# Two-layer transformer trunk with delta-rule, attention, spatial-gating and feed-forward mixing

A Trainium2 kernel in Tile, and a series of changes to it. Each change is traced through the code, then its result is given.

The kernel keeps 256 tokens of width 2048 in `xres` and runs two mixing layers, each followed by a gated feed-forward. Every `proj_a` or `proj_b` call streams weights through `st`, splits them into `hi` and `lo` float32r parts on ScalarE and VectorE, and accumulates on TensorE into one of two `acc` tiles in PSUM. In the first layer, four `quarter` generators (a chunked delta rule) and two groups of `rope` and `attention` generators sit in the queue `side`; each `tick` inside a projection steps only `side[0]`, so their instructions interleave with the projections. Buffers are tagged slots (`RA`, `RB`, `AT`, `H`, `TR`, `sk` and others) that are given out at first write in code order per tag and returned after the last reader. Semaphores between engines are generated from these reads and writes, so a wrong slot budget appears as a circle of waits.

## The inputs

The reference program's inputs, by name, type and shape:

~~~text
x: float32 [1, 256, 2048]
mix_norm: float32 [2, 2048]
ffn_norm: float32 [2, 2048]
ffn_w_gate: float32 [2, 2048, 5632]
ffn_w_up: float32 [2, 2048, 5632]
ffn_w_down: float32 [2, 5632, 2048]
ev_w_in: float32 [1, 2048, 6432]
ev_mu: float32 [1, 3360]
ev_w0: float32 [1, 1024]
ev_w_dec_up: float32 [1, 64, 1024]
ev_a0: float32 [1, 1024]
ev_w_a_up: float32 [1, 64, 1024]
ev_w_g_up: float32 [1, 160, 1024]
ev_k_k: float32 [1, 1024]
ev_k_a: float32 [1, 1024]
ev_r_k: float32 [1, 16, 64]
ev_lnx_w: float32 [1, 1024]
ev_lnx_b: float32 [1, 1024]
ev_lam_q1: float32 [1, 64]
ev_lam_k1: float32 [1, 64]
ev_lam_q2: float32 [1, 64]
ev_lam_k2: float32 [1, 64]
ev_subln_g: float32 [1, 128]
ev_w_out: float32 [1, 2048, 2048]
od_w_in: float32 [1, 2048, 4096]
od_ln_g: float32 [1, 2048]
od_ln_b: float32 [1, 2048]
od_w_s: float32 [1, 16, 128, 128]
od_b_s: float32 [1, 16, 128]
od_w_out: float32 [1, 2048, 2048]
final_norm: float32 [2048]
~~~

## The kernel

This version passes the check below.

~~~python
import math
from collections import deque
from contextlib import ExitStack
import concourse.bass as bass
import concourse.tile as tile
from concourse import mybir
from concourse._compat import with_exitstack
F32 = mybir.dt.float32
F32R = mybir.dt.float32r
AF = mybir.ActivationFunctionType
ALU = mybir.AluOpType
AX = mybir.AxisListType
PSUM = bass.MemoryType.PSUM
D = 2048
KT = 16
HID = 5632
C = 1024
EPS = 1e-6
LAMBDA_INIT = 0.8 - 0.6 * math.exp(-0.3 * 0)
CDEC = math.exp(-0.5)
RATE = 2.0
NSK = 7
VEC = {}
_n = 0
for _name, _w in (("mix0", 16), ("ffn0", 16), ("mix1", 16), ("ffn1", 16), ("mu", 27), ("w0", 8), ("a0", 8),
                  ("k_k", 8), ("k_a", 8), ("r_k", 8), ("lnx_w", 8), ("lnx_b", 8), ("subln", 1)):
    VEC[_name] = (_n, _w)
    _n += _w
NVEC = _n
CON = {}
_n = 0
for _name, _w in (("ident", 128), ("ones", 128), ("b64", 128), ("sel", 8), ("exp", 256)):
    CON[_name] = (0, _n, _w)
    _n += _w
NC0 = _n
_n = 0
for _name, _w in (("bDT", 128), ("bOT", 128), ("bS", 128), ("bI", 128), ("mDT", 64), ("id64", 64)):
    CON[_name] = (1, _n, _w)
    _n += _w
CON["amask"] = (2, 0, 128)
CON["tri"] = (2, 128, 128)
CON["cos"] = (2, 256, 128)
CON["sin"] = (2, 384, 128)
CON_AT = {1: (0, 640), 2: (640, 512)}
NC1 = 1152
@with_exitstack
def trunk_kernel(
    ctx: ExitStack,
    tc: tile.TileContext,
    x: bass.AP,
    w_in: bass.AP,
    w_out: bass.AP,
    w_gate: bass.AP,
    w_up: bass.AP,
    w_down: bass.AP,
    od_in: bass.AP,
    od_out: bass.AP,
    w_s: bass.AP,
    b_s: bass.AP,
    vec: bass.AP,
    w_da: bass.AP,
    w_g: bass.AP,
    lam: bass.AP,
    rows: bass.AP,
    con0: bass.AP,
    con1: bass.AP,
    out: bass.AP,
):
    nc = tc.nc
    V, S, T, G = nc.vector, nc.scalar, nc.tensor, nc.gpsimd
    cpool = ctx.enter_context(tc.tile_pool(name="cpool", bufs=1))
    wpool = ctx.enter_context(tc.tile_pool(name="wpool", bufs=4))
    pool = ctx.enter_context(tc.tile_pool(name="pool", bufs=1))
    ps_acc = ctx.enter_context(tc.tile_pool(name="ps_acc", bufs=2, space=PSUM))
    ps_sm = ctx.enter_context(tc.tile_pool(name="ps_sm", bufs=4, space=PSUM))
    uid = [0]
    def nm(s):
        uid[0] += 1
        return f"{s}_{uid[0]}"
    NB = {"H": 24, "RA": 9, "RB": 15, "AT": 10}
    def slot(tag, dtype=F32):
        return pool.tile([128, 512], dtype, tag=tag, name=nm(tag), bufs=NB[tag])
    def temp(tag, bufs, shape=(128, 512)):
        return pool.tile(list(shape), F32, tag=tag, name=nm(tag), bufs=bufs)
    def small(shape, tag, bufs=2):
        return pool.tile(list(shape), F32, tag=tag, name=nm(tag), bufs=bufs)
    def sm():
        return ps_sm.tile([128, 512], F32, tag="sm", name=nm("sm"))
    def bc(ap, axis, n):
        a = ap.unsqueeze(axis)
        shape = list(a.shape)
        shape[axis] = n
        return a.to_broadcast(shape)
    def r3(ap, k):
        return ap.rearrange("p (k f) -> p k f", k=k)
    xres = cpool.tile([128, 2, D], F32, name="xres")
    vc = cpool.tile([128, NVEC], F32, name="vc")
    c0 = cpool.tile([128, NC0], F32, name="c0")
    def vcol(name, j=0):
        o, _ = VEC[name]
        return vc[:, o + j : o + j + 1]
    nc.scalar.dma_start(c0, con0)
    nc.scalar.dma_start(vc, vec)
    xv = x.rearrange("(t p) d -> p t d", p=128)
    for n in range(4):
        eng = nc.sync if n % 2 == 0 else nc.scalar
        eng.dma_start(xres[:, :, 512 * n : 512 * n + 512], xv[:, :, 512 * n : 512 * n + 512])
    ident = c0[:, CON["ident"][1] : CON["ident"][1] + 128]
    ones = c0[:, CON["ones"][1] : CON["ones"][1] + 128]
    ctile = {0: c0}
    def load_consts(which, tag):
        for i in which:
            o, w = CON_AT[i]
            ctile[i] = slot(tag)[:, :w] if tag else small([128, w], f"con{i}", 1)
            nc.scalar.dma_start(ctile[i], con1[:, o : o + w])
    def cc(name):
        i, o, w = CON[name]
        return ctile[i][:, o : o + w]
    def wchunk(src, nk, ncol):
        st = wpool.tile([128, 1024], F32, tag="st", name=nm("st"), bufs=3)
        n = nk * ncol
        nc.sync.dma_start(r3(st[:, :n], nk), src.rearrange("(k p) c -> p k c", p=128))
        parts = []
        for h in range(2):
            hi = wpool.tile([128, 512], F32R, tag="hi", name=nm("hi"), bufs=5)
            lo = wpool.tile([128, 512], F32R, tag="lo", name=nm("lo"), bufs=5)
            half = st[:, h * n // 2 : (h + 1) * n // 2]
            S.copy(hi[:, : n // 2], half)
            V.tensor_sub(lo[:, : n // 2], half, hi[:, : n // 2])
            for k in range(nk // 2):
                parts.append((hi[:, k * ncol : (k + 1) * ncol], lo[:, k * ncol : (k + 1) * ncol]))
        return parts
    side = deque()
    credit = [0.0, 1.0]
    def advance():
        while side:
            try:
                next(side[0])
                return
            except StopIteration:
                side.popleft()
    def tick():
        credit[0] += credit[1]
        while credit[0] >= 1.0:
            credit[0] -= 1.0
            advance()
    def finish(gen):
        while gen in side:
            advance()
    def add_side(gen):
        side.append(gen)
        return gen
    def split(dst, src):
        S.copy(dst[:, 0:256], src)
        V.tensor_sub(dst[:, 256:512], src, dst[:, 0:256])
    def proj_a(w, col, ncol, act):
        nmt = ncol // 128
        acc = ps_acc.tile([128, 2, 512], F32, tag="acc", name=nm("acc"))
        last = KT - 1
        for ch in range(KT // 4):
            parts = wchunk(w[512 * ch : 512 * ch + 512, col : col + ncol], 4, ncol)
            for k, (hi, lo) in enumerate(parts):
                kt = 4 * ch + k
                for m in range(nmt):
                    ms = slice(128 * m, 128 * m + 128)
                    if kt < last:
                        T.matmul(acc[:, m, :], hi[:, ms], act[kt], start=kt == 0, stop=False)
                        T.matmul(acc[:, m, 0:256], lo[:, ms], act[kt][:, 0:256], start=False, stop=False)
                    else:
                        T.matmul(acc[:, m, 0:256], lo[:, ms], act[kt][:, 0:256], start=False, stop=False)
                        T.matmul(acc[:, m, :], hi[:, ms], act[kt], start=False, stop=True)
                if k % 2:
                    tick()
        return acc
    def comb_a(acc, nmt, rb, dst):
        tmp = temp("TA", 2)
        t3 = r3(tmp, 2)[:, :nmt]
        S.copy(t3, acc[:, :nmt, 256:512])
        V.tensor_add(dst, acc[:, :nmt, 0:256], t3)
        V.tensor_mul(dst, dst, bc(rb, 1, nmt))
    def proj_b(w, row, col, acts):
        acc = ps_acc.tile([128, 2, 512], F32, tag="acc", name=nm("acc"))
        nk = len(acts)
        for ch in range(nk // 2):
            r = row + 256 * ch
            for k, (hi, lo) in enumerate(wchunk(w[r : r + 256, col : col + 512], 2, 512)):
                a = acts[2 * ch + k]
                first, last = ch == 0 and k == 0, ch == nk // 2 - 1 and k == 1
                for t in range(2):
                    xh = a[:, 128 * t : 128 * t + 128]
                    xl = a[:, 256 + 128 * t : 256 + 128 * t + 128]
                    T.matmul(acc[:, t, :], xh, hi, start=first, stop=False)
                    T.matmul(acc[:, t, :], xh, lo, start=False, stop=False)
                    T.matmul(acc[:, t, :], xl, hi, start=False, stop=last)
                tick()
        return acc
    class Norm:
        def __init__(self, gain=None):
            self.gain = gain
            self.ss = small([128, 8], "ss")
            self.act = [slot("H", F32R) for _ in range(KT)] if gain else None
        def chunk(self, n):
            cs = slice(512 * n, 512 * n + 512)
            for t in range(2):
                junk = temp("TA", 2)
                S.activation(junk, xres[:, t, cs], AF.Square, accum_out=self.ss[:, 4 * t + n : 4 * t + n + 1])
            if self.gain is None:
                return
            for h in range(2):
                p = r3(sm(), 2)
                for k in range(2):
                    kt = 4 * n + 2 * h + k
                    for t in range(2):
                        T.transpose(p[:, k, 128 * t : 128 * t + 128], xres[:, t, 128 * kt : 128 * kt + 128], ident)
                for k in range(2):
                    kt = 4 * n + 2 * h + k
                    g = vcol(self.gain, kt)
                    S.activation(self.act[kt][:, 0:256], p[:, k, :], AF.Copy, scale=g)
                    V.scalar_tensor_tensor(self.act[kt][:, 256:512], p[:, k, :], g, self.act[kt][:, 0:256], op0=ALU.mult, op1=ALU.subtract)
        def end(self, row=True):
            s2 = small([128, 2], "s2")
            V.tensor_reduce(s2, r3(self.ss, 2), axis=AX.X, op=ALU.add)
            V.tensor_scalar(s2, s2, 1.0 / D, EPS, op0=ALU.mult, op1=ALU.add)
            S.activation(s2, s2, AF.Sqrt)
            self.rstd = small([128, 2], "rstd")
            V.reciprocal(self.rstd, s2)
            if not row:
                return
            dg = temp("TR", 5, (128, 256))
            p = sm()
            for t in range(2):
                V.tensor_scalar_mul(dg[:, 128 * t : 128 * t + 128], ident, self.rstd[:, t : t + 1])
                T.matmul(p[:, 128 * t : 128 * t + 128], ones, dg[:, 128 * t : 128 * t + 128], start=True, stop=True)
            self.rb = small([128, 256], "rb", 1)
            S.copy(self.rb, p[:, 0:256])
    def add_x(acc, n):
        for t in range(2):
            xs = xres[:, t, 512 * n : 512 * n + 512]
            V.tensor_add(xs, acc[:, t, :], xs)
    def out_proj(w, segs, acts, norm):
        for i, (k0, k1) in enumerate(segs):
            for n in range(4):
                acc = proj_b(w, 128 * k0, 512 * n, acts[k0:k1])
                add_x(acc, n)
                if norm is not None and i == len(segs) - 1:
                    norm.chunk(n)
    def ffn(layer, norm, nxt):
        hf = []
        tags = ["RA"] * NB["RA"] + ["RB"] * NB["RB"] + ["AT"] * NB["AT"] + ["H"] * (NB["H"] - KT) + ["QQ"] * 2
        for mp in range(HID // 256):
            ag = proj_a(w_gate[layer], 256 * mp, 256, norm.act)
            au = proj_a(w_up[layer], 256 * mp, 256, norm.act)
            g = temp("TR", 5)
            comb_a(ag, 2, norm.rb, r3(g, 2))
            S.activation(g, g, AF.Silu)
            u = temp("TR", 5)
            comb_a(au, 2, norm.rb, r3(u, 2))
            V.tensor_mul(u, u, g)
            for k in range(2):
                tag = tags[2 * mp + k]
                if tag == "QQ":
                    if k == 0:
                        qq = pool.tile([128, 1024], F32R, tag="QQ", name=nm("QQ"), bufs=1)
                    h = qq[:, 512 * k : 512 * k + 512]
                else:
                    h = slot(tag, F32R)
                split(h, u[:, 256 * k : 256 * k + 256])
                hf.append(h)
        nx = nxt()
        out_proj(w_down[layer], [(0, HID // 128)], hf, nx)
        return nx
    norm = Norm("mix0")
    for n in range(4):
        norm.chunk(n)
    norm.end()
    act, rb, rstd = norm.act, norm.rb, norm.rstd
    load_consts([1], None)
    load_consts([2], None)
    omu = cpool.tile([128, 27], F32, name="omu")
    mo = VEC["mu"][0]
    V.tensor_scalar(omu, vc[:, mo : mo + 27], -1.0, 1.0, op0=ALU.mult, op1=ALU.add)
    lamt = small([128, 256], "sk", NSK)
    nc.scalar.dma_start(lamt, lam.partition_broadcast(128))
    lamp = small([128, 256], "sk", NSK)[:, 0:128]
    nlam = cpool.tile([128, 1], F32, name="nlam")
    l2 = small([128, 2], "s2")
    l4 = r3(lamt, 4)
    V.tensor_mul(r3(lamp, 2), l4[:, 0:4:2, :], l4[:, 1:4:2, :])
    V.tensor_reduce(l2, r3(lamp, 2), axis=AX.X, op=ALU.add)
    S.activation(l2, l2, AF.Exp)
    V.tensor_sub(nlam, l2[:, 1:2], l2[:, 0:1])
    V.tensor_scalar(nlam, nlam, LAMBDA_INIT, None, op0=ALU.subtract)
    g08 = cpool.tile([128, 1], F32, name="g08")
    V.tensor_scalar(g08, vcol("subln"), 1.0 - LAMBDA_INIT, None, op0=ALU.mult)
    def shifted(acc, nmt, mu_j, dst):
        zb = r3(temp("TA", 2), 2)
        comb_a(acc, nmt, rb, zb[:, :nmt, :])
        for j in range(nmt):
            S.activation(dst[:, j, :], zb[:, j, :], AF.Copy, scale=omu[:, mu_j + j : mu_j + j + 1])
            V.scalar_tensor_tensor(dst[:, j, 1:256], zb[:, j, 0:255], vcol("mu", mu_j + j), dst[:, j, 1:256], op0=ALU.mult, op1=ALU.add)
    lw = cpool.tile([128, 3, 256], F32, name="lw")
    shifted(proj_a(w_in, 3072, 256, act), 2, 24, lw[:, 0:2, :])
    S.activation(lw[0:64, 0, :], lw[0:64, 0, :], AF.Tanh)
    shifted(proj_a(w_in, 3328, 128, act), 1, 26, lw[:, 2:3, :])
    S.activation(lw[:, 1:3, :], lw[:, 1:3, :], AF.Sigmoid)
    nkk = cpool.tile([128, 8], F32, name="nkk")
    V.tensor_scalar_mul(nkk, vc[:, VEC["k_k"][0] : VEC["k_k"][0] + 8], -1.0)
    y = [None] * KT
    def rkv(q):
        res = []
        for i in range(3):
            t = slot("RA")
            shifted(proj_a(w_in, 1024 * i + 256 * q, 256, act), 2, 8 * i + 2 * q, r3(t, 2))
            res.append(t)
        return res
    def sk():
        return small([128, 256], "sk", NSK)
    def quarter(q, r_, k_, v_):
        j0 = 2 * q
        r2, k2, v2 = (r3(t, 2) for t in (r_, k_, v_))
        wda = sk()
        nc.scalar.dma_start(wda, w_da[:, 256 * q : 256 * q + 256])
        pw, pa = r3(sm(), 2), r3(sm(), 2)
        for j in range(2):
            js = slice(128 * j, 128 * j + 128)
            T.matmul(pw[:, j, :], wda[0:64, js], lw[0:64, 0, :], start=True, stop=True)
            T.matmul(pa[:, j, :], wda[64:128, js], lw[64:128, 0, :], start=True, stop=True)
        sg, a_ = temp("TR", 5), temp("TR", 5)
        for j in range(2):
            S.activation(r3(sg, 2)[:, j, :], pw[:, j, :], AF.Sigmoid, bias=vcol("w0", j0 + j))
            S.activation(r3(a_, 2)[:, j, :], pa[:, j, :], AF.Sigmoid, bias=vcol("a0", j0 + j))
        yield
        cum = temp("TR", 5)
        for c in range(8):
            cs = slice(64 * c, 64 * c + 64)
            V.tensor_tensor_scan(cum[:, cs], ones[:, 0:64], sg[:, cs], 0.0, op0=ALU.mult, op1=ALU.add)
        sq = temp("TR", 5)
        for j in range(2):
            S.activation(r3(sq, 2)[:, j, :], k2[:, j, :], AF.Square, scale=vcol("k_k", j0 + j))
        p = sm()
        for j in range(2):
            T.matmul(p[0:4, 0:256], cc("sel")[:, 4 * j : 4 * j + 4], r3(sq, 2)[:, j, :], start=j == 0, stop=j == 1)
        rn = sk()[0:4, :]
        V.tensor_scalar(rn, p[0:4, 0:256], 1e-24, None, op0=ALU.max)
        S.activation(rn, rn, AF.Sqrt)
        V.reciprocal(rn, rn)
        yield
        pin = temp("TR", 5)
        S.activation(pin, cum, AF.Exp, scale=-CDEC)
        pinv = temp("TR", 5)
        S.activation(pinv, cum, AF.Exp, scale=CDEC)
        pl = small([128, 8], "pl", 2)
        V.tensor_copy(pl, r3(pin, 8)[:, :, 63])
        qq = pool.tile([128, 1024], F32, tag="QQ", name=nm("QQ"), bufs=1)
        q4 = qq.rearrange("p (u s f) -> p u s f", u=4, s=4)
        V.tensor_mul(r3(qq, 4)[:, :, 64:192], r3(r_, 4), r3(pin, 4))
        yield
        pe = r3(sm(), 2)
        for j in range(2):
            T.matmul(pe[:, j, :], cc("exp")[0:4, 128 * j : 128 * j + 128], rn, start=True, stop=True)
        kk = temp("TR", 5)
        for j in range(2):
            V.scalar_tensor_tensor(r3(kk, 2)[:, j, :], k2[:, j, :], nkk[:, j0 + j : j0 + j + 1], pe[:, j, :], op0=ALU.mult, op1=ALU.mult)
        yield
        bh, kh, bv = (slot("RA") for _ in range(3))
        kk4 = kk.rearrange("p (u s f) -> p u s f", u=4, s=2)
        pin4 = pin.rearrange("p (u s f) -> p u s f", u=4, s=2)
        V.tensor_mul(q4[:, :, 0:4:3, 1:64], kk4[:, :, :, 1:64], pin4[:, :, :, 0:63])
        V.tensor_copy(q4[:, :, 0:4:3, 0:1], kk4[:, :, :, 0:1])
        V.scalar_tensor_tensor(bh, kk, -1.0, a_, op0=ALU.mult, op1=ALU.mult)
        V.tensor_mul(bh, bh, pinv)
        yield
        kn = temp("TR", 5)
        for j in range(2):
            V.tensor_scalar(r3(kn, 2)[:, j, :], r3(a_, 2)[:, j, :], -1.0, vcol("k_a", j0 + j), op0=ALU.add, op1=ALU.mult)
        V.scalar_tensor_tensor(kn, kn, 1.0, k_, op0=ALU.add, op1=ALU.mult)
        V.tensor_mul(kh, kn, pinv)
        yield
        bo = temp("TR", 5)
        for j in range(2):
            V.scalar_tensor_tensor(r3(bo, 2)[:, j, :], r2[:, j, :], vcol("r_k", j0 + j), r3(kn, 2)[:, j, :], op0=ALU.mult, op1=ALU.mult)
        pb = sm()
        T.matmul(pb, cc("b64"), bo, start=True, stop=True)
        V.tensor_mul(bv, pb, v_)
        yield
        tm = []
        for src in (bh, kh, v_):
            p = sm()
            for i in range(2):
                for j in range(2):
                    o = 256 * i + 128 * j
                    T.transpose(p[:, o : o + 128], r3(src, 2)[:, j, 128 * i : 128 * i + 128], ident)
            t = slot("RB")
            S.copy(t, p)
            tm.append(t)
            yield
        bt, kt_, vt = tm
        def fm(t, e, j, c):
            return t[64 * e : 64 * e + 64, 256 * j + 64 * c : 256 * j + 64 * c + 64]
        def tok(t, e, j, i, ps=slice(0, 128)):
            o = 256 * i + 128 * j + 64 * e
            return t[ps, o : o + 64]
        def un(t, u):
            return t[:, 64 * u : 64 * u + 64]
        def bd(t, u):
            return t[:, 128 * u : 128 * u + 128]
        units = [(j, i) for j in range(2) for i in range(2)]
        xx = slot("RB")
        inv, rbd, kbd = [], [], []
        def masked(src, name):
            t = slot("RB")
            V.tensor_mul(t.rearrange("p (u b f) -> p u b f", u=4, b=2), bc(r3(src, 4), 2, 2),
                         bc(cc(name).rearrange("p (b f) -> p b f", b=2), 1, 4))
            return t
        def spread(src):
            t = slot("RB")
            G.memset(t, 0.0)
            t4 = t.rearrange("p (u b f) -> p u b f", u=4, b=2)
            for b in range(2):
                ps = slice(64 * b, 64 * b + 64)
                S.copy(t4[ps, :, b, :], r3(src[ps, 0:256], 4))
            return t
        def gather(p):
            t = sk()
            p4 = p.rearrange("p (u b f) -> p u b f", u=4, b=2)
            S.copy(r3(t[0:64], 4), p4[0:64, :, 0, :])
            V.tensor_copy(r3(t[64:128], 4), p4[64:128, :, 1, :])
            return t
        def prod(lhs, rhs):
            p = sm()
            for u in range(4):
                T.matmul(un(p, u), bd(lhs, u), un(rhs, u), start=True, stop=True)
            return p[:, 0:256]
        def flip(t):
            p = sm()
            for u in range(4):
                T.transpose(bd(p, u), bd(t, u), ident)
            return p
        def plus(p, base):
            t = sk()
            V.tensor_add(t, p, base)
            return t
        for e in range(2):
            es = slice(64 * e, 64 * e + 64)
            p1, p2 = sm(), sm()
            for lhs, half in ((bh, 0), (kh, 256)):
                for u, (j, i) in enumerate(units):
                    for b in range(2):
                        l = fm(lhs, e, j, 2 * i + b)
                        rows_ = slice(64 * b, 64 * b + 64)
                        cols_ = slice(half + 64 * u, half + 64 * u + 64)
                        T.matmul(p1[rows_, cols_], l, q4[es, u, 3 * b, :], start=True, stop=True)
                        T.matmul(p2[rows_, cols_], l, q4[es, u, 1 + b, :], start=True, stop=True)
                    yield
            dtb = masked(p1[:, 0:256], "bDT")
            dts = sk()
            V.tensor_mul(r3(dts, 4), r3(p1[:, 0:256], 4), bc(cc("mDT"), 1, 4))
            q1 = sk()
            V.tensor_add(r3(q1, 4), r3(dts, 4), bc(cc("id64"), 1, 4))
            yield
            otb = masked(p1[:, 0:256], "bOT")
            akb = masked(p1[:, 256:512], "bS")
            yield
            rbd.append(masked(p2[:, 0:256], "bI"))
            kbd.append(masked(p2[:, 256:512], "bI"))
            p = flip(dtb)
            dnb = slot("RB")
            S.copy(dnb, p)
            dns = gather(p)
            yield
            p = prod(dtb, dns)
            d2s = sk()
            V.tensor_copy(d2s, p)
            d2b = spread(p)
            yield
            d2tb = spread(prod(dnb, dts))
            yield
            px = sm()
            for u, (j, i) in enumerate(units):
                T.matmul(un(px, u), bd(akb, u), tok(vt, e, j, i), start=True, stop=True)
            S.copy(r3(xx, 4)[:, :, 64 * e : 64 * e + 64], r3(px[:, 0:256], 4))
            yield
            pp = plus(prod(d2b, q1), q1)
            yield
            d4b = spread(prod(d2tb, d2s))
            yield
            h = pp
            for _ in range(3):
                h = plus(prod(d4b, h), pp)
                yield
            rt = h
            rs = gather(flip(spread(rt)))
            yield
            fb = spread(prod(otb, rs))
            yield
            h = rt
            for _ in range(3):
                h = plus(prod(fb, h), rt)
                yield
            inv.append(h)
        yt = slot("RB")
        sb = None
        for c in range(4):
            i, b = c // 2, c % 2
            ps = slice(64 * b, 64 * b + 64)
            if b == 0:
                u_ = small([128, 256], "ut", 3)
                ysb = small([128, 256], "ysb", 1)
            if c == 0:
                G.memset(ysb[ps, :], 0.0)
                def gsl(j, e):
                    o = 128 * (2 * j) + 64 * e
                    return xx[ps, o : o + 64]
            else:
                pg = sm()
                for j in range(2):
                    u = 2 * j + i
                    o = 256 * u + 128 * b
                    T.matmul(pg[:, 128 * j : 128 * j + 128], qq[:, o : o + 128], sb[:, 128 * j : 128 * j + 128], start=True, stop=True)
                gt = small([128, 256], "ut", 3)
                V.tensor_add(r3(gt[ps, :], 2), r3(pg[ps, 0:256], 2), xx[ps, :].rearrange("p (j i f) -> p j i f", j=2, i=2)[:, :, i, :])
                os = slice(64 - 64 * b, 128 - 64 * b)
                S.copy(ysb[ps, :], pg[os, 0:256])
                def gsl(j, e):
                    o = 128 * j + 64 * e
                    return gt[ps, o : o + 64]
            yield
            pu = sm()
            for j in range(2):
                for e in range(2):
                    o = 128 * j + 64 * e
                    T.matmul(pu[ps, o : o + 64], un(inv[e], 2 * j + i)[ps], gsl(j, e), start=True, stop=True)
            S.copy(u_[ps, :], pu[ps, 0:256])
            yield
            if c < 3:
                p = sm()
                for j in range(2):
                    for e in range(2):
                        o = 128 * j + 64 * e
                        dst = p[64 * e : 64 * e + 64, 64 * j : 64 * j + 64]
                        T.matmul(dst, tok(bt, e, j, i, ps), u_[ps, o : o + 64], start=True, stop=False)
                        T.matmul(dst, tok(kt_, e, j, i, ps), tok(vt, e, j, i, ps), start=False, stop=True)
                sn = small([128, 256], "sb", 2)
                G.memset(sn, 0.0)
                for e in range(2):
                    es = slice(64 * e, 64 * e + 64)
                    nw = r3(sn[es, :], 2)[:, :, es]
                    plb = bc(pl[es, :].rearrange("p (j c) -> p j c", j=2)[:, :, c], 2, 64)
                    if sb is None:
                        V.tensor_mul(nw, r3(p[es, 0:128], 2), plb)
                    else:
                        V.tensor_add(nw, r3(p[es, 0:128], 2), r3(sb[es, :], 2)[:, :, es])
                        V.tensor_mul(nw, nw, plb)
                sb = sn
                yield
            if b == 1:
                py = sm()
                for j in range(2):
                    for e in range(2):
                        o = 128 * j + 64 * e
                        u = 2 * j + i
                        T.matmul(py[:, o : o + 64], bd(rbd[e], u), u_[:, o : o + 64], start=True, stop=False)
                        T.matmul(py[:, o : o + 64], bd(kbd[e], u), tok(vt, e, j, i), start=False, stop=True)
                V.tensor_add(yt[:, 256 * i : 256 * i + 256], py[:, 0:256], ysb)
                yield
        y8 = r3(yt, 8)
        mean = small([128, 8], "mean", 1)
        V.tensor_reduce(mean, y8, axis=AX.X, op=ALU.add)
        V.tensor_scalar_mul(mean, mean, 1.0 / 64)
        V.tensor_sub(y8, y8, bc(mean, 2, 64))
        yield
        sq = temp("TR", 5)
        S.activation(sq, yt, AF.Square)
        var = small([128, 8], "var", 1)
        V.tensor_reduce(var, r3(sq, 8), axis=AX.X, op=ALU.add)
        V.tensor_scalar(var, var, 1.0 / 64, 64e-5, op0=ALU.mult, op1=ALU.add)
        S.activation(var, var, AF.Sqrt)
        V.reciprocal(var, var)
        V.tensor_mul(y8, y8, bc(var, 2, 64))
        yield
        wg1, wg2 = sk(), sk()
        nc.scalar.dma_start(wg1, w_g[0:128, 256 * q : 256 * q + 256])
        nc.scalar.dma_start(wg2[0:32, :], w_g[128:160, 256 * q : 256 * q + 256])
        pg = r3(sm(), 2)
        for j in range(2):
            js = slice(128 * j, 128 * j + 128)
            T.matmul(pg[:, j, :], wg1[:, js], lw[:, 1, :], start=True, stop=False)
            T.matmul(pg[:, j, :], wg2[0:32, js], lw[0:32, 2, :], start=False, stop=True)
        pt = r3(sm(), 2)
        for i in range(2):
            for j in range(2):
                o = 256 * i + 128 * j
                T.transpose(pt[:, j, 128 * i : 128 * i + 128], yt[:, o : o + 128], ident)
        yield
        yo = temp("TR", 5)
        for j in range(2):
            yj = r3(yo, 2)[:, j, :]
            V.scalar_tensor_tensor(yj, pt[:, j, :], vcol("lnx_w", j0 + j), r3(bv, 2)[:, j, :], op0=ALU.mult, op1=ALU.add)
            V.scalar_tensor_tensor(yj, yj, vcol("lnx_b", j0 + j), pg[:, j, :], op0=ALU.add, op1=ALU.mult)
            y[j0 + j] = slot("H", F32R)
            split(y[j0 + j], yj)
        yield
    def attn_proj(g, i):
        acc = proj_b(w_in, 0, 3 * C + 288 + 512 * g + 1024 * i, act)
        res = []
        for t in range(2):
            d = slot("AT")
            S.activation(d, acc[:, t, :], AF.Copy, scale=rstd[:, t : t + 1])
            res.append(d)
        return res
    def rope(src, dst):
        for t in range(2):
            a, b = temp("TR", 5), temp("TR", 5)
            s8 = r3(src[t], 8)
            V.tensor_mul(r3(a, 8), s8, bc(cc("cos")[:, 64 * t : 64 * t + 64], 1, 8))
            V.tensor_mul(r3(b, 8)[:, :, 0:32], s8[:, :, 32:64], bc(cc("sin")[:, 64 * t : 64 * t + 32], 1, 8))
            V.tensor_mul(r3(b, 8)[:, :, 32:64], s8[:, :, 0:32], bc(cc("sin")[:, 64 * t + 32 : 64 * t + 64], 1, 8))
            V.tensor_add(src[t], a, b)
            yield
        for hp in range(2):
            p = r3(sm(), 2)
            for hh in range(2):
                for t in range(2):
                    o = 128 * (2 * hp + hh)
                    T.transpose(p[:, hh, 128 * t : 128 * t + 128], src[t][:, o : o + 128], ident)
            d = slot("AT")
            S.copy(d, p)
            dst.append(r3(d, 2))
            yield
    def attention(g, qT, kT, vv):
        ob = [slot("AT") for _ in range(2)]
        ssq = small([128, 8], "ssq", 1)
        for h in range(4):
            hp, hh = h // 2, h % 2
            nmx = small([128, 4], "nmx")
            lsum = small([128, 4], "lsum")
            pr = []
            pss = [sm(), sm()]
            for m in range(2):
                ms = slice(64 * m, 64 * m + 64)
                T.matmul(pss[m][:, 0:128], qT[hp][ms, hh, 0:128], kT[hp][ms, hh, 0:128], start=True, stop=True)
                T.matmul(pss[m][:, 128:384], qT[hp][ms, hh, 128:256], kT[hp][ms, hh, 0:256], start=True, stop=True)
            for m in range(2):
                s = temp("TR", 5)[:, 0:384]
                s3, q3 = r3(s, 3), r3(pss[m][:, 0:384], 3)
                V.scalar_tensor_tensor(s3[:, 0:3:2, :], q3[:, 0:3:2, :], 0.125, bc(cc("amask"), 1, 2), op0=ALU.mult, op1=ALU.add)
                V.tensor_scalar_mul(s3[:, 1, :], q3[:, 1, :], 0.125)
                for b in range(2):
                    bs = slice(0, 128) if b == 0 else slice(128, 384)
                    k = 2 * m + b
                    V.tensor_reduce(nmx[:, k : k + 1], s[:, bs], axis=AX.X, op=ALU.max, negate=True)
                    S.activation(s[:, bs], s[:, bs], AF.Exp, bias=nmx[:, k : k + 1], accum_out=lsum[:, k : k + 1])
                pr.append(s)
            yield
            V.reciprocal(lsum, lsum)
            V.tensor_scalar_mul(lsum[:, 2:4], lsum[:, 2:4], nlam)
            for b in range(2):
                bs = slice(0, 128) if b == 0 else slice(128, 384)
                V.tensor_scalar_mul(pr[1][:, bs], pr[1][:, bs], lsum[:, 2 + b : 3 + b])
                V.scalar_tensor_tensor(pr[0][:, bs], pr[0][:, bs], lsum[:, b : b + 1], pr[1][:, bs], op0=ALU.mult, op1=ALU.add)
            yield
            p = sm()
            for b in range(3):
                T.transpose(p[:, 128 * b : 128 * b + 128], pr[0][:, 128 * b : 128 * b + 128], ident)
            aT = temp("TR", 5)[:, 0:384]
            S.copy(aT, p[:, 0:384])
            yield
            po = sm()
            hs = slice(128 * h, 128 * h + 128)
            T.matmul(po[:, 0:128], aT[:, 0:128], vv[0][:, hs], start=True, stop=True)
            T.matmul(po[:, 128:256], aT[:, 128:256], vv[0][:, hs], start=True, stop=False)
            T.matmul(po[:, 128:256], aT[:, 256:384], vv[1][:, hs], start=False, stop=True)
            oh = ob[hp][:, 256 * hh : 256 * hh + 256]
            V.tensor_copy(oh, po[:, 0:256])
            for b in range(2):
                junk = temp("TA", 2)
                S.activation(junk[:, 0:128], oh[:, 128 * b : 128 * b + 128], AF.Square, accum_out=ssq[:, 2 * h + b : 2 * h + b + 1])
            yield
        V.tensor_scalar(ssq, ssq, 1.0 / 128, 1e-5, op0=ALU.mult, op1=ALU.add)
        S.activation(ssq, ssq, AF.Sqrt)
        V.reciprocal(ssq, ssq)
        for hp in range(2):
            V.tensor_mul(r3(ob[hp], 4), r3(ob[hp], 4), bc(ssq[:, 4 * hp : 4 * hp + 4], 2, 128))
            yield
            p = sm()
            for k in range(4):
                T.transpose(p[:, 128 * k : 128 * k + 128], ob[hp][:, 128 * k : 128 * k + 128], ident)
            for hh in range(2):
                kt = 8 + 4 * g + 2 * hp + hh
                y[kt] = slot("RB", F32R)
                src = p[:, 256 * hh : 256 * hh + 256]
                S.activation(y[kt][:, 0:256], src, AF.Copy, scale=g08)
                V.scalar_tensor_tensor(y[kt][:, 256:512], src, g08, y[kt][:, 0:256], op0=ALU.mult, op1=ALU.subtract)
            yield
    gens = {}
    res = {}
    def start(name, gen):
        gens[name] = add_side(gen)
    def ap_(g, i):
        t = attn_proj(g, i)
        if i == 2:
            start(f"a{g}", attention(g, res[g, 0], res[g, 1], t))
        else:
            res[g, i] = []
            start(f"r{g}{i}", rope(t, res[g, i]))
    credit[1] = RATE
    start("q0", quarter(0, *rkv(0)))
    ap_(0, 0)
    ap_(0, 1)
    start("q1", quarter(1, *rkv(1)))
    ap_(0, 2)
    start("q2", quarter(2, *rkv(2)))
    finish(gens["a0"])
    out_proj(w_out, [(8, 12)], y, None)
    start("q3", quarter(3, *rkv(3)))
    for i in range(3):
        ap_(1, i)
    finish(gens["q3"])
    norm = Norm("ffn0")
    out_proj(w_out, [(0, 8)], y, None)
    finish(gens["a1"])
    out_proj(w_out, [(12, 16)], y, norm)
    norm.end()
    norm = ffn(0, norm, lambda: Norm("mix1"))
    norm.end()
    act, rb, rstd = norm.act, norm.rb, norm.rstd
    lng, lnb = [], []
    for n in range(4):
        for lst, i in ((lng, 0), (lnb, 1)):
            t = slot("RB")
            nc.scalar.dma_start(t, rows[i, 512 * n : 512 * n + 512].partition_broadcast(128))
            lst.append(t)
    bst = []
    for n in range(4):
        t = slot("AT")
        nc.scalar.dma_start(t, b_s[0, 512 * n : 512 * n + 512].partition_broadcast(128))
        bst.append(t)
    vn = [[None] * 4 for _ in range(2)]
    stats = [small([128, 24], "bst6", 2) for _ in range(2)]
    for n in range(4):
        acc = proj_b(od_in, 0, D + 512 * n, act)
        for t in range(2):
            d = slot("RA")
            S.activation(d, acc[:, t, :], AF.Gelu, scale=rstd[:, t : t + 1])
            V.bn_stats(stats[t][:, 6 * n : 6 * n + 6], d)
            vn[t][n] = d
    for t in range(2):
        mv = small([128, 2], "mv", 2)
        V.bn_aggr(mv, stats[t])
        V.tensor_scalar(mv[:, 1:2], mv[:, 1:2], 1e-5, None, op0=ALU.add)
        S.activation(mv[:, 1:2], mv[:, 1:2], AF.Sqrt)
        V.reciprocal(mv[:, 1:2], mv[:, 1:2])
        for n in range(4):
            d = vn[t][n]
            V.tensor_scalar(d, d, mv[:, 0:1], mv[:, 1:2], op0=ALU.subtract, op1=ALU.mult)
            V.tensor_mul(d, d, lng[n])
            V.tensor_add(d, d, lnb[n])
    wst = []
    for q in range(4):
        wt = slot("AT")
        nc.scalar.dma_start(r3(wt, 4), w_s[4 * q : 4 * q + 4].rearrange("g t s -> t g s"))
        p = sm()
        for k in range(4):
            T.transpose(p[:, 128 * k : 128 * k + 128], wt[:, 128 * k : 128 * k + 128], ident)
        d = slot("RB")
        V.tensor_mul(r3(d, 4), r3(p, 4), bc(cc("tri"), 1, 4))
        wst.append(d)
    y = []
    for mp in range(8):
        au = proj_a(od_in, 256 * mp, 256, act)
        u = temp("TR", 5)
        comb_a(au, 2, rb, r3(u, 2))
        S.activation(u, u, AF.Gelu)
        p = r3(sm(), 2)
        for k in range(2):
            gidx = 2 * mp + k
            ws = wst[gidx // 4][:, 128 * (gidx % 4) : 128 * (gidx % 4) + 128]
            for t in range(2):
                ts_ = slice(128 * t, 128 * t + 128)
                T.matmul(p[:, k, ts_], vn[t][gidx // 4][:, 128 * (gidx % 4) : 128 * (gidx % 4) + 128], ws, start=True, stop=True)
        sv = temp("TR", 5)
        bs2 = r3(bst[mp // 2][:, 256 * (mp % 2) : 256 * (mp % 2) + 256], 2)
        V.tensor_add(sv.rearrange("p (k t f) -> p k t f", k=2, t=2), p.rearrange("p k (t f) -> p k t f", t=2), bc(bs2, 2, 2))
        V.tensor_mul(u, sv, u)
        for k in range(2):
            kt = 2 * mp + k
            d = slot("H" if kt < NB["H"] - KT else ("AT" if kt < NB["H"] - KT + 4 else "RB"), F32R)
            split(d, u[:, 256 * k : 256 * k + 256])
            y.append(d)
    norm = Norm("ffn1")
    out_proj(od_out, [(0, 16)], y, norm)
    norm.end()
    fn = ffn(1, norm, Norm)
    fn.end(row=False)
    fg = []
    for n in range(4):
        t = temp("TR", 5)
        nc.scalar.dma_start(t, rows[2, 512 * n : 512 * n + 512].partition_broadcast(128))
        fg.append(t)
    ov = out.rearrange("(t p) d -> p t d", p=128)
    for n in range(4):
        for t in range(2):
            xs = xres[:, t, 512 * n : 512 * n + 512]
            V.scalar_tensor_tensor(xs, xs, fn.rstd[:, t : t + 1], fg[n], op0=ALU.mult, op1=ALU.mult)
            (nc.sync if t == 0 else nc.scalar).dma_start(ov[:, t, 512 * n : 512 * n + 512], xs)
_INS = ["x", "w_in", "w_out", "w_gate", "w_up", "w_down", "od_in", "od_out", "w_s", "b_s", "vec", "w_da", "w_g", "lam", "rows", "con0", "con1"]
def _constants():
    import numpy as np
    con0 = np.zeros((128, NC0), np.float32)
    con1 = np.zeros((128, NC1), np.float32)
    def put(name, a):
        i, o, w = CON[name]
        a = np.asarray(a, np.float32)
        dst, o = (con0, o) if i == 0 else (con1, CON_AT[i][0] + o)
        dst[: a.shape[0], o : o + w] = a
    put("ident", np.eye(128))
    put("ones", np.ones((128, 128)))
    p = np.arange(128)
    put("b64", (p[:, None] // 64 == p[None, :] // 64))
    sel = np.zeros((128, 2, 4))
    ex = np.zeros((4, 2, 128))
    for j in range(2):
        for e in range(2):
            sel[64 * e : 64 * e + 64, j, 2 * j + e] = 1
            ex[2 * j + e, j, 64 * e : 64 * e + 64] = 1
    put("sel", sel.reshape(128, 8))
    put("exp", ex.reshape(4, 256))
    a, b = p[:, None], p[None, :]
    blk = a // 64 == b // 64
    a, b = a % 64, b % 64
    same = a // 16 == b // 16
    put("bDT", blk & (b > a) & same)
    put("bOT", blk & (b > a) & ~same)
    put("bS", blk & (b > a))
    put("bI", blk & (b >= a))
    put("mDT", ((b > a) & same)[:, :64])
    put("id64", (a == b)[:, :64])
    q, k = p[:, None], p[None, :]
    tri = np.where(q >= k, 0.0, -1e30)
    put("amask", tri)
    put("tri", k >= q)
    inv = (10000.0 ** (-np.arange(0, 64, 2, dtype=np.float32) / np.float32(64))).astype(np.float32)
    ang = np.arange(256, dtype=np.float32)[:, None] * inv[None, :]
    cos, sin = np.cos(ang).astype(np.float32), np.sin(ang).astype(np.float32)
    cs = np.concatenate([cos, cos], 1).reshape(2, 128, 64).transpose(1, 0, 2).reshape(128, 128)
    sn = np.concatenate([-sin, sin], 1).reshape(2, 128, 64).transpose(1, 0, 2).reshape(128, 128)
    put("cos", cs)
    put("sin", sn)
    return con0, con1
def kernel(**inputs):
    import numpy as np
    import concourse.bacc as bacc
    from concourse.bass_utils import run_bass_kernel_spmd
    I = {k: np.asarray(v) for k, v in inputs.items()}
    def cols(v):
        return np.ascontiguousarray(v.reshape(-1, 128).T)
    mu = I["ev_mu"][0]
    mu = np.concatenate([mu, np.zeros(96, mu.dtype)])
    vec = np.concatenate(
        [cols(I["mix_norm"][0]), cols(I["ffn_norm"][0]), cols(I["mix_norm"][1]), cols(I["ffn_norm"][1]), cols(mu)]
        + [cols(I["ev_" + n][0]) for n in ("w0", "a0", "k_k", "k_a", "r_k", "lnx_w", "lnx_b", "subln_g")], 1)
    con0, con1 = _constants()
    dev = {
        "x": I["x"][0],
        "w_in": I["ev_w_in"][0],
        "w_out": I["ev_w_out"][0],
        "w_gate": I["ffn_w_gate"],
        "w_up": I["ffn_w_up"],
        "w_down": I["ffn_w_down"],
        "od_in": I["od_w_in"][0],
        "od_out": I["od_w_out"][0],
        "w_s": I["od_w_s"][0],
        "b_s": I["od_b_s"].reshape(1, 2048),
        "vec": vec,
        "w_da": np.concatenate([I["ev_w_dec_up"][0], I["ev_w_a_up"][0]], 0),
        "w_g": I["ev_w_g_up"][0],
        "lam": np.concatenate([I["ev_lam_" + n][0] for n in ("q1", "k1", "q2", "k2")]),
        "rows": np.stack([I["od_ln_g"][0], I["od_ln_b"][0], I["final_norm"]]),
        "con0": con0,
        "con1": con1,
    }
    nc = bacc.Bacc("TRN2", target_bir_lowering=False, num_devices=1)
    arrays, args = {}, []
    for name in _INS:
        a = np.ascontiguousarray(dev[name])
        arrays[f"in_{name}"] = a
        args.append(nc.dram_tensor(f"in_{name}", a.shape, mybir.dt.from_np(a.dtype), kind="ExternalInput").ap())
    args.append(nc.dram_tensor("out_0", (256, D), F32, kind="ExternalOutput").ap())
    with tile.TileContext(nc) as tc:
        trunk_kernel(tc, *args)
    r = run_bass_kernel_spmd(nc, [arrays], core_ids=[0])
    return r.results[0]["out_0"].reshape(1, 256, D)
~~~

## The check

Each version is built for the chip and then run in the instruction-level simulator with its race detector on. The run must end, and the outputs must be finite and agree with the reference within bounds. A version can fail by a data race (a PSUM bank conflict among them), a semaphore race, a deadlock, NaN or inf, wrong values, a read of memory that it has not written, or a refusal by the build. The simulator fills memory that was never written with NaN and refuses most reads of bytes that still belong to an earlier tile. Tile gives a tile its slot at its first write; tiles of one tag take their slots in the order in which the code first writes them, while other ready work may be reordered; a deadlock over slots is found when the kernel is built.

## Change 1, to the kernel above

~~~diff
--- before.py
+++ after.py
@@ -279,9 +279,9 @@
     omu = cpool.tile([128, 27], F32, name="omu")
     mo = VEC["mu"][0]
     V.tensor_scalar(omu, vc[:, mo : mo + 27], -1.0, 1.0, op0=ALU.mult, op1=ALU.add)
-    lamt = small([128, 256], "sk", NSK)
+    lamt = temp("TR", 5, (128, 256))
     nc.scalar.dma_start(lamt, lam.partition_broadcast(128))
-    lamp = small([128, 256], "sk", NSK)[:, 0:128]
+    lamp = small([128, 256], "rb", 1)[:, 0:128]
     nlam = cpool.tile([128, 1], F32, name="nlam")
     l2 = small([128, 2], "s2")
     l4 = r3(lamt, 4)
@@ -706,17 +706,18 @@
     credit[1] = RATE
     start("q0", quarter(0, *rkv(0)))
     ap_(0, 0)
+    start("q1", quarter(1, *rkv(1)))
     ap_(0, 1)
-    start("q1", quarter(1, *rkv(1)))
     ap_(0, 2)
     start("q2", quarter(2, *rkv(2)))
+    ap_(1, 0)
+    start("q3", quarter(3, *rkv(3)))
+    ap_(1, 1)
+    ap_(1, 2)
+    norm = Norm("ffn0")
     finish(gens["a0"])
     out_proj(w_out, [(8, 12)], y, None)
-    start("q3", quarter(3, *rkv(3)))
-    for i in range(3):
-        ap_(1, i)
     finish(gens["q3"])
-    norm = Norm("ffn0")
     out_proj(w_out, [(0, 8)], y, None)
     finish(gens["a1"])
     out_proj(w_out, [(12, 16)], y, norm)
~~~

The change moves `lamt` from tag `sk` to `TR` and `lamp` from `sk` to `rb`, and it issues `quarter(1)`, `quarter(3)` and the second attention group's projections earlier. Two things are to be checked: whether `norm.rb` can give up the single `rb` slot without any remaining read of it waiting on `lamp`, and whether `out_proj` over `(8, 12)` can free `y[8]` to `y[11]` without waiting on `RB` tiles of `quarter`.

`self.rb` takes the one `rb` slot in `norm.end()`, and its readers are the `comb_a` multiplies by `bc(rb, 1, nmt)` through `rkv(3)`. `lamp` is the next `rb` tile and waits for all of them. At two steps per tick, `ap_(0, 1)` and `ap_(0, 2)` emit 64 of the 75 steps of `quarter(1)`. The first projection of `rkv(2)` emits the other 11, four of `rope` and one of `attention`; the second emits `attention` steps 2 to 17.

So all eight `junk` tiles of `TA` precede the `tmp` of that second projection. `junk` reads `oh`, which descends from `lsum` times `nlam`, and `nlam` from `lamp`. The circle is closed: `lamp` waits for `comb_a` in `rkv(2)`, its `tmp` for `junk`, `junk` for `lamp`. Both `acc` slots stay with `rkv(2)`.

`y[8]` to `y[11]` take four of 15 `RB` slots, and `quarter(2)` needs 12 at its second `dnb`, one too many: a second fault. It is not reached, since `k_` and `v_` of `quarter(2)` come from those stuck projections.

Verdict: it deadlocks.

Result: the version deadlocked.

~~~text
DeadlockException: Deadlock detected!
Tile rb_42_206 (needed by I-209, InstTensorTensor from kernel.py::288) is waiting for a slot of tag 'rb' of pool 'pool' (bufs=1); all of that tag's slots are held by rb_38_196.
Tile sb_1004_4304 (needed by I-4305, InstMemset from kernel.py::544) is waiting for a slot of tag 'sb' of pool 'pool' (bufs=2); all of that tag's slots are held by sb_982_4195, sb_987_4228.
Tile acc_782_3369 (needed by I-3380, InstMatmult from kernel.py::192) is waiting for a slot of tag 'acc' of pool 'ps_acc' (bufs=2); all of that tag's slots are held by acc_691_2963, acc_753_3232.
Tile hi_819_3492 (needed by I-3494, InstTensorCopy from kernel.py::128) is waiting for a slot of tag 'hi' of pool 'wpool' (bufs=5); all of that tag's slots are held by hi_784_3372, hi_786_3376, hi_804_3441, hi_806_3445, hi_817_3488.
[cut]
~~~

## Change 2, to the kernel above

~~~diff
--- before.py
+++ after.py
@@ -246,7 +246,7 @@
                     norm.chunk(n)
     def ffn(layer, norm, nxt):
         hf = []
-        tags = ["RA"] * NB["RA"] + ["RB"] * NB["RB"] + ["AT"] * NB["AT"] + ["H"] * (NB["H"] - KT) + ["QQ"] * 2
+        tags = ["QQ"] * 2 + ["RA"] * NB["RA"] + ["RB"] * NB["RB"] + ["AT"] * NB["AT"] + ["H"] * (NB["H"] - KT)
         for mp in range(HID // 256):
             ag = proj_a(w_gate[layer], 256 * mp, 256, norm.act)
             au = proj_a(w_up[layer], 256 * mp, 256, norm.act)
~~~

The change moves the two `QQ` entries of the `tags` list in `ffn` from its end to its front, so the first pair of hidden tiles uses that buffer. Two things are to be checked: whether both halves of `qq` are allocated and filled within one `mp` after its earlier holder is released, and whether the shifted `RA`, `RB`, `AT` and `H` entries each find a slot free beside `norm.act`.

`tags[0]` and `tags[1]` are both `"QQ"`, so at `mp` 0 the `k == 0` pass allocates `qq`, and two `split` calls fill columns 0 to 511 and 512 to 1023. In `ffn(0)` the slot's earlier holder is `quarter(3)`, whose last read of its `qq` is the `pg` matmul at `c == 3`. The ticks up to `finish(gens["q3"])` emit that earlier, and the quarter reads nothing of `ffn`. In `ffn(1)` the holder is the `qq` of `ffn(0)`, read last by `out_proj` over `w_down[0]`, which is also complete without anything of `ffn(1)`. The buffer is free both times.

The list still holds 2 + 9 + 15 + 10 + 8 = 44 entries for 44 tiles, and each tag gets no more than its slots: `norm.act` has 16 of 24 `H`, leaving eight. Earlier holders in `RA`, `RB`, `AT` and `H` are read by the projections, by the generators, by the second mixer's loops, or by an `out_proj` before a `norm.end()`, none of which needs the `ffn` call that follows. `hf.append(h)` keeps index and weight row matched whatever the tag.

Verdict: it passes the check.

Result: the version passed the check.

## Change 3, to the kernel above

~~~diff
--- before.py
+++ after.py
@@ -18,8 +18,8 @@
 EPS = 1e-6
 LAMBDA_INIT = 0.8 - 0.6 * math.exp(-0.3 * 0)
 CDEC = math.exp(-0.5)
-RATE = 2.0
-NSK = 7
+RATE = 1.9
+NSK = 4
 VEC = {}
 _n = 0
 for _name, _w in (("mix0", 16), ("ffn0", 16), ("mix1", 16), ("ffn1", 16), ("mu", 27), ("w0", 8), ("a0", 8),
~~~

The change lowers `RATE` from 2.0 to 1.9 and cuts the slots of tag `sk` from 7 to 4. Two things are to be checked: whether at most four `sk` tiles must be live at once in `quarter`, with `inv[0]` held through the second pass over `e`, and whether the order of first writes that the slower `tick` gives lets every `RA`, `RB` and `AT` slot be released in time.

With `inv[0]` held, the second pass over `e` is fullest with `dts`, `q1`, `dns`; then `dts`, `q1`, `d2s`; then `q1`, `d2s`, `pp`. Each makes four. `d2s` copies the product that is the only reader of `dns`, and `dts` ends with `prod(dnb, dts)` ahead of `pp`. In the loops an old `h` is read only by the product its successor adds, so `inv[0]`, the base and the new `h` make three. Later two `inv` tiles meet `wg1` and `wg2`; `lamt` and `lamp` are two. Four slots serve.

`tick` steps only `side[0]`, so generators keep their order. `ap_(0, 2)` with `rkv(2)` gives 40 ticks, 76 steps, against 75 in `quarter(1)`; six `RA` tiles plus three from the next `rkv` are nine. `out_proj` over `(8, 12)` ends with at most 32 steps of `quarter(2)` emitted, and its reads of `y[8]` to `y[11]` need nothing from that quarter, whose twelfth live `RB` tile, `dnb`, comes at step 45. `AT` holds four `rope` inputs, four outputs and two value tiles, ten; `ob` reuses the inputs' slots.

Verdict: it passes the check.

Result: the version passed the check.

## Change 4, to the kernel above

~~~diff
--- before.py
+++ after.py
@@ -706,17 +706,18 @@
     credit[1] = RATE
     start("q0", quarter(0, *rkv(0)))
     ap_(0, 0)
+    start("q1", quarter(1, *rkv(1)))
     ap_(0, 1)
-    start("q1", quarter(1, *rkv(1)))
     ap_(0, 2)
     start("q2", quarter(2, *rkv(2)))
+    ap_(1, 0)
+    start("q3", quarter(3, *rkv(3)))
+    ap_(1, 1)
+    ap_(1, 2)
+    norm = Norm("ffn0")
     finish(gens["a0"])
     out_proj(w_out, [(8, 12)], y, None)
-    start("q3", quarter(3, *rkv(3)))
-    for i in range(3):
-        ap_(1, i)
     finish(gens["q3"])
-    norm = Norm("ffn0")
     out_proj(w_out, [(0, 8)], y, None)
     finish(gens["a1"])
     out_proj(w_out, [(12, 16)], y, norm)
~~~

The change starts `quarter(1)` and `quarter(3)` earlier and issues the second group's `ap_` calls and `Norm("ffn0")` before `out_proj` over `(8, 12)`. Two things are to be checked: whether that `out_proj` can free `y[8]` to `y[11]` without waiting on `quarter` tiles that need their `RB` slots, and whether ten `AT` slots serve `ap_(1, 0)` to `ap_(1, 2)` beside the live `rope` and `attention` tiles.

`out_proj` over `(8, 12)` alone reads the finished `y[8]` to `y[11]`, four `RB` tiles first written before those of `quarter(2)`. In its second pass over `e` that quarter holds `bt`, `kt_`, `vt`, `xx`, two `rbd`, two `kbd`, `dtb`, `otb` and `akb`: 11, and 4 + 11 fills all 15. `dnb` is the sixteenth. `dtb` cannot leave first: `prod(dtb, dns)` needs `gather(p)`, which reads the bank of `p` after `S.copy(dnb, p)`. Accesses to one bank of one tile stay in code order, since the Trainium skill ("PSUM — Partial Sum Buffer") says even reads by two engines collide. `akb` waits too, its `px` following that product in `sm`. So `dnb` needs the `out_proj`.

Ten `AT` slots suffice by count, but order binds. `rkv(3)` emits the end of `quarter(2)` and then `rope` for `ap_(1, 0)`. That `rope` takes `TR` tiles after the quarter's `yo`, and its `AT` outputs precede those of `ap_(1, 1)`. Both `acc` slots therefore stay with `ap_(1, 1)` and `ap_(1, 2)`, `out_proj` gets none, `y[8]` stays live, and `dnb` waits forever.

Verdict: it deadlocks.

Result: the version deadlocked.

~~~text
DeadlockException: Deadlock detected!
Tile sb_1004_4304 (needed by I-4305, InstMemset from kernel.py::544) is waiting for a slot of tag 'sb' of pool 'pool' (bufs=2); all of that tag's slots are held by sb_982_4195, sb_987_4228.
Tile RB_924_3951 (needed by I-3952, InstTensorCopy from kernel.py::468) is waiting for a slot of tag 'RB' of pool 'pool' (bufs=15); all of that tag's slots are held by RB_760_3256, RB_761_3259, RB_763_3276, RB_764_3279, RB_815_3484, RB_822_3507, RB_824_3514, RB_825_3522, RB_848_3627, RB_849_3629, RB_911_3914, RB_914_3920, RB_915_3922, RB_921_3942, RB_922_3944.
Tile acc_1264_5324 (needed by I-5335, InstMatmult from kernel.py::192) is waiting for a slot of tag 'acc' of pool 'ps_acc' (bufs=2); all of that tag's slots are held by acc_1044_4482, acc_1150_4899.
[cut]
~~~

## Change 5, to the kernel above

~~~diff
--- before.py
+++ after.py
@@ -279,9 +279,9 @@
     omu = cpool.tile([128, 27], F32, name="omu")
     mo = VEC["mu"][0]
     V.tensor_scalar(omu, vc[:, mo : mo + 27], -1.0, 1.0, op0=ALU.mult, op1=ALU.add)
-    lamt = small([128, 256], "sk", NSK)
+    lamt = temp("TR", 5, (128, 256))
     nc.scalar.dma_start(lamt, lam.partition_broadcast(128))
-    lamp = small([128, 256], "sk", NSK)[:, 0:128]
+    lamp = small([128, 256], "rb", 1)[:, 0:128]
     nlam = cpool.tile([128, 1], F32, name="nlam")
     l2 = small([128, 2], "s2")
     l4 = r3(lamt, 4)
~~~

The change allocates `lamt` under tag `TR` and `lamp` under tag `rb`, which has one slot, instead of both under `sk`. Two things are to be checked: whether every later read of `norm.rb` in `shifted` can finish without waiting on `lamp` or on `nlam` computed from it, and whether `lamt` gives back its `TR` slot before `quarter`, `rope` and `attention` need all five.

`self.rb` is written in `norm.end()` and holds the only `rb` slot until its last reader, a `comb_a` multiply by `bc(rb, 1, nmt)`; calls of `shifted` with this `rb` run through `rkv(3)`. `lamp` is the next tile of the tag, first written by `V.tensor_mul(r3(lamp, 2), ...)`, so it waits for `rkv(3)`. Ahead of `rkv(3)` stands `out_proj(w_out, [(8, 12)], y, None)`. Its four `acc` tiles are first written before the three of `rkv(3)`, and its first matmul reads `y[8]`. `attention` builds `y[8]` from `pr[1]` scaled by `lsum[:, 2:4]`, which `nlam` multiplies, and `nlam` comes from `lamp`.

The circle closes over one slot: `lamp` waits for `self.rb`, `self.rb` for `rkv(3)`, its `acc` for the `out_proj`, that for `y[8]`, and `y[8]` for `lamp`.

`lamt` is read only by that same multiply, so it keeps one `TR` slot. The remaining four cover the peak of `quarter` (`a_`, `cum`, `pin`, `pinv`), the two of `rope` and the three of `attention`; the stop is at `rb`.

Verdict: it deadlocks.

Result: the version deadlocked.

~~~text
DeadlockException: Deadlock detected!
Tile rb_42_206 (needed by I-209, InstTensorTensor from kernel.py::288) is waiting for a slot of tag 'rb' of pool 'pool' (bufs=1); all of that tag's slots are held by rb_38_196.
Tile sb_1005_4311 (needed by I-4312, InstMemset from kernel.py::544) is waiting for a slot of tag 'sb' of pool 'pool' (bufs=2); all of that tag's slots are held by sb_978_4184, sb_988_4235.
Tile hi_822_3502 (needed by I-3504, InstTensorCopy from kernel.py::128) is waiting for a slot of tag 'hi' of pool 'wpool' (bufs=5); all of that tag's slots are held by hi_789_3386, hi_791_3390, hi_807_3448, hi_809_3452, hi_820_3498.
Tile st_850_3631 (needed by I-3632, InstDMACopy from kernel.py::122) is waiting for a slot of tag 'st' of pool 'wpool' (bufs=3); all of that tag's slots are held by st_819_3496, st_829_3540, st_835_3581.
[cut]
~~~
